# A change to a kernel

A Trainium2 kernel in raw Bass. Each change is traced through the code before it is run; then its result is given, and at the end why.

## The inputs

From the reference program:

~~~python
D_MODEL = 1024
BATCH = 1
SEQ = 512
DEPTH = 1
NSA_HEADS = 8
NSA_KV_GROUPS = 2
NSA_HEAD_DIM = 64
CMP_LEN = 32
CMP_STRIDE = 16
CMP_HIDDEN = 256
SEL_BLOCK = 64
SEL_TOPK = 16
WINDOW = 512
MLA_HEADS = 8
MLA_NOPE = 64
MLA_ROPE = 32
MLA_V = 64
MLA_Q_RANK = 384
MLA_KV_RANK = 256
ROPE_THETA = 10000.0
D_FF = 4 * D_MODEL
Q_BLOCK = 128
EPS = 1e-6
FORCE_BONUS = 1000.0
NSA_HG = NSA_HEADS // NSA_KV_GROUPS
NSA_Q_DIM = NSA_HEADS * NSA_HEAD_DIM
NSA_KV_DIM = NSA_KV_GROUPS * NSA_HEAD_DIM
IN_SPLITS = (NSA_Q_DIM, NSA_KV_DIM, NSA_KV_DIM, NSA_KV_DIM, NSA_KV_DIM, NSA_KV_DIM, NSA_KV_DIM,
             3 * NSA_HEADS, MLA_Q_RANK, MLA_KV_RANK, MLA_ROPE, D_MODEL, D_MODEL)
IN_DIM = sum(IN_SPLITS)
MIX_WIDTH = D_MODEL
M_HEADS = 4
M_HEAD_DIM = (MIX_WIDTH // 2) // M_HEADS
M_WIDTH = M_HEADS * M_HEAD_DIM
CONV_WIDTH = 4
CHUNK = 64
D_HEADS = 4
D_HEAD_DIM = (MIX_WIDTH // 2) // (2 * D_HEADS)
D_WIDTH = D_HEADS * 2 * D_HEAD_DIM
P_HEADS = 8
N_KEYS = 128
P_TOPK = 16
def setup_inputs(seed=0):
    out = dict(first_inputs(seed))
    for name, value in second_inputs(seed + 1).items():
        if name != "x":
            out[name + "_2"] = value
    return out
def setup_inputs(seed=0):
    import zlib
    import numpy as np
    out = dict(_drawn_inputs(seed))
    spreads = {}
    factors = {'b_ada': 3.286,
     'g_mix': 4.855,
     'pe_ck': 8.0,
     'w_ck1': 2.669,
     'pe_cv': 6.224,
     'g_cq': 8.0,
     'g_ckv': 8.0,
     'ada_b_2': 3.416,
     'norm1_g_2': 8.0,
     'conv_b_2': 25.184,
     'mlstm_norm_g_2': 8.0,
     'lambda_q1_2': 3.866,
     'lambda_k1_2': 3.61,
     'lambda_q2_2': 4.738,
     'lambda_k2_2': 4.072,
     'diff_norm_g_2': 8.0,
     'norm2_g_2': 8.0,
     'peer_w_query_2': 3.432,
     'peer_sub_keys_2': 3.425,
     'peer_u_2': 3.867,
     'peer_v_2': 3.453,
     'final_g_2': 8.416}
    for name, (base, spread) in spreads.items():
        noise = np.random.default_rng([zlib.crc32(name.encode()), seed]).standard_normal(out[name].shape)
        drawn = base * np.exp(spread * noise) if base else spread * noise
        out[name] = __import__('jax').numpy.asarray(drawn.astype(out[name].dtype))
    for name, factor in factors.items():
        out[name] = (out[name] * factor).astype(out[name].dtype)
    return out
~~~

## The kernel

This version passes the check below. Parts that the changes do not touch are left out, as marked.

~~~python
from contextlib import ExitStack
import numpy as np
import concourse.bass as bass
from concourse import mybir
ALU = mybir.AluOpType
ACT = mybir.ActivationFunctionType
AXX = mybir.AxisListType.X
F32 = mybir.dt.float32
U32 = mybir.dt.uint32
P = 128
D = 1024
S = 512
T = S // P
KD = D // P
FF = 4 * D
EPS = 1e-6
BIG = 1e30
NH, NG, HG, DH = 8, 2, 4, 64
NC = S // 16 - 1
CMP_END0, CMP_STRIDE = 31, 16
MLA_SCALE = 96.0 ** -0.5
NSA_SCALE = 64.0 ** -0.5
MH = 4
PH, PK, NKEY = 8, 16, 128
NEXP = NKEY * NKEY
NSLOT = PH * PK
GRP = 8
BLK = 4096
MLA_FENCE = 7
STREAM = [
    ("in1", [(4, 4)] * 3 + [(6, 6)]), ("uq", [(8, 8)]), ("ukv", [(8, 8)]),
    ("ck", [(1, 0)]), ("cv", [(1, 0)]), ("gab", [(4, 4)] * 4), ("on", [(8, 8)]), ("om", [(8, 8)]), ("out1", [(4, 4)] * 2), ("fc1", [(4, 4)] * 8),
    ("fc2", [(1, 1)] * 8), ("in2", [(4, 4)] * 5 + [(1, 1)] + [(4, 4)] * 2), ("out2", [(4, 4)] * 2), ("pq", [(4, 4)] * 4),
    ("sk", [(T, 0)]),
]
BLOCK0, MM0, EV0, MM_THROUGH = {}, {}, {}, []
_b = _m = _e = 0
for _name, _blocks in STREAM:
    BLOCK0[_name], MM0[_name], EV0[_name] = _b, _m, _e
# ... lines 40 to 42 left out
NBLK = _b
PARAMS = [("c", 8), ("b_ada", 48), ("g_mix", 8), ("g_mlp", 8), ("g_cq", 3), ("g_ckv", 2), ("c2", 8),
# ... lines 45 to 50 left out
NPRM = _o
CONSTS = [("ident", 128), ("mask", 512), ("rope", 512), ("sel", 512), ("iota", 16)]
# ... lines 53 to 56 left out
NCST = _o
NORMS = [("x", 8), ("cq", 3), ("ckv", 2), ("mid", 8), ("fin", 8), ("n1", 8), ("n2", 8)]
# ... lines 59 to 62 left out
def build(nc, ap, out):
    with ExitStack() as ctx:
        def sb(name, shape, dt=F32):
            return ctx.enter_context(nc.sbuf_tensor(name, shape, dt))
        def sem(name):
            return ctx.enter_context(nc.semaphore(name))
        PS = ctx.enter_context(nc.psum_tensor("PS", [P, 8, 512], F32))
        ring = [sb(f"ring{i}", [P, BLK]) for i in range(2)]
        xT = sb("xT", [P, KD, S])
        hT = sb("hT", [P, KD, S])
# ... lines 73 to 75 left out
        sq = sb("sq", [P, 2, S])
        rstd = sb("rstd", [P, S])
        modc = sb("modc", [P, 48])
        modc2 = sb("modc2", [P, 48])
        scl = sb("scl", [P, 16])
        smalls = sb("smalls", [P, 512])
        ARENA = 32100
        arena = sb("arena", [P, ARENA])
        def area(kib, *dims, parts=P):
            n = int(np.prod(dims))
            o = int(kib * 256)
            assert o + n <= ARENA, (kib, dims)
            a = arena[0:parts, o:o + n]
            if len(dims) == 2:
                return a.rearrange("p (a b) -> p a b", a=dims[0])
            if len(dims) == 3:
                return a.rearrange("p (a b c) -> p a b c", a=dims[0], b=dims[1])
            return a
# ... lines 94 to 96 left out
        def const(name, rows=slice(0, P)):
            return cst[rows, CCOL[name]:CCOL[name] + dict(CONSTS)[name]]
        ident = const("ident")
# ... lines 100 to 133 left out
        abc = area(91, 4, S)
        abcm = area(99, 4, S)
        catT = hT
        pq = area(0, 16, S)
        sc = area(32, 16, NKEY)
        sc2 = area(40, 16, NKEY)
        cand = area(48, PH, PK * PK)
        cand2 = area(56, PH, PK * PK)
        oneh = area(64, NSLOT, PK)
        oneh2 = area(72, NSLOT, PK)
        xtok = area(80, T, D)
        h2tok = area(96, T, D)
        eidx = area(112, T, NSLOT).bitcast(U32)
        gate = area(114, T, NSLOT)
        dots = area(116, NSLOT)
        wexp = area(117, T, NSLOT)
        tkv = area(119, 16, PK)
        tki = area(120, 16, PK).bitcast(U32)
        tkf = area(121, 16, PK)
        fpos = area(122, NSLOT).bitcast(U32)
        fpi = area(122.5, NSLOT).bitcast(U32)
        fpf = area(123, NSLOT)
        fval = area(123.5, NSLOT)
        selv = area(124, 2, NSLOT)
        sm8 = area(125, 4, PH)
        ubuf = area(0, GRP, D)
        acc = area(32, 2, D)
        g2row = area(40, D)
        fgrow = area(44, D)
        def small(a, n, rows=slice(0, P)):
            return smalls[rows, a:a + n]
        hid = small(0, 124)
# ... lines 166 to 176 left out
        w8 = small(68, 8)
# ... lines 178 to 181 left out
        w_loaded = [sem("w_loaded0"), sem("w_loaded1")]
        mm_done = sem("mm_done")
        evac = sem("evac")
# ... lines 185 to 193 left out
            def __init__(self, eng, s):
                self.eng, self.s, self.n = eng, s, 0
# ... lines 196 to 202 left out
            def wait(self):
                self.eng.wait_ge(self.s, self.n)
        fences = {}
        def fence(eng, name):
            k = fences[name] = fences.get(name, 0) + 1
            eng.drain().then_inc(stage_done, 1)
            eng.wait_ge(stage_done, 3 * k)
        def tile(i):
            return slice(i * P, (i + 1) * P)
        def bank(b, n=512, rows=slice(0, P)):
            return PS[rows, b, 0:n]
        def block_arrived(pe, n):
            pe.wait_ge(w_loaded[n % 2], 16 * (n // 2 + 1))
        def norm_act(act, name, src, n, dst=None, shift=None):
            b, k = NORM0[name]
            for c in range(n):
                if b + c >= 2:
                    act.wait_ge(nrm_mm, b + c - 1)
                act.activation(sq[:, c % 2, :], src(c), ACT.Square).then_inc(nrm_sq, 1)
            act.wait_ge(nrm_ms, k + 1)
            act.activation(rstd[:, :], rstd[:, :], ACT.Sqrt).then_inc(nrm_rt, 1)
            if shift is not None:
                for c in range(n):
                    act.wait_ge(nrm_h, b + c + 1)
                    act.activation(dst(c), dst(c), ACT.Identity, bias=shift(c))
        def norm_pe(pe, name, n):
            b, k = NORM0[name]
            if k:
                pe.wait_ge(nrm_ms, k)
            for c in range(n):
                pe.wait_ge(nrm_sq, b + c + 1)
                pe.matmul(bank(7), ones[:, :], sq[:, c % 2, :], start=(c == 0), stop=(c == n - 1)).then_inc(nrm_mm, 1)
        def norm_dve(dve, own, name, src, n, dst, gain):
            b, k = NORM0[name]
            dve.wait_ge(nrm_mm, b + n)
            if b:
                dve.wait_ge(nrm_h, b)
            dve.tensor_scalar(rstd[:, :], bank(7), 1.0 / (n * P), EPS, ALU.mult, ALU.add).then_inc(nrm_ms, 1)
            dve.wait_ge(nrm_rt, k + 1)
            own(dve.reciprocal(rstd[:, :], rstd[:, :]))
            for c in range(n):
                dve.scalar_tensor_tensor(out=dst(c), in0=src(c), scalar=gain(c), in1=rstd[:, :],
                                         op0=ALU.mult, op1=ALU.mult).then_inc(nrm_h, 1)
# ... lines 246 to 267 left out
        def chunk_pe(pe, name, j, lhs, rhs, dst=None, n=512):
            if j >= 2:
                pe.wait_ge(evac, EV0[name] + j - 1)
            o = bank(j % 2, n) if dst is None else dst
            for a, (l, r) in enumerate(zip(lhs, rhs)):
                ins = pe.matmul(o, l, r, start=(a == 0), stop=(a == len(lhs) - 1))
            ins.then_inc(mm_done, 1)
        def layer_pe(pe, name, nblk, kc, act_in):
            per = BLK // kc // P
            for n in range(nblk):
# ... lines 278 to 280 left out
                for m in range(per):
                    chunk_pe(pe, name, n * per + m, [w[:, k, m * P:(m + 1) * P] for k in range(kc)],
                             [act_in(k) for k in range(kc)])
        def layer_pe_loop(pe, name, nblk, kc, act_in):
            per = BLK // kc // P
            with pe.Fori(0, nblk // 2) as i:
                for s in range(2):
                    pe.wait_ge(w_loaded[s], i * 16 + 16 * (BLOCK0[name] // 2 + 1))
                    w = ring[s][:, :].rearrange("p (k m) -> p k m", k=kc)
                    for m in range(per):
                        j = s * per + m
                        pe.wait_ge(evac, i * (2 * per) + EV0[name] + j - 1)
                        for k in range(kc):
                            ins = pe.matmul(bank(j % 2), w[:, k, m * P:(m + 1) * P], act_in(k),
                                            start=(k == 0), stop=(k == kc - 1))
                        ins.then_inc(mm_done, 1)
        class Attention:
            def __init__(self, name, units, kind, n_tok_cols=512):
# ... lines 299 to 312 left out
            def pe(self, pe):
                U = self.units
# ... lines 315 to 349 left out
            def act(self, act):
                U = self.units
# ... lines 352 to 379 left out
            def dve(self, dve, own):
                U = self.units
# ... lines 382 to 420 left out
        def nsa_units():
            U = []
# ... lines 423 to 460 left out
        def mla_units():
            U = []
# ... lines 463 to 470 left out
        def diff_units():
            U = []
# ... lines 473 to 482 left out
        def mlstm_units():
            U = []
# ... lines 485 to 504 left out
        def per_head(a, n, w):
            return a.unsqueeze(2).to_broadcast([P, n, w])
        def heads(a, n):
            return a.rearrange("p (h d) -> p h d", h=n)
# ... lines 509 to 576 left out
        fc_sq = sem("fc_squared")
        cv_sum = sem("conv_summed")
        gr, gr_x = sem("gate_rows"), sem("gate_rows_abs")
        dot_cp, w_cp = sem("dots_copied"), sem("weights_copied")
        gr_act = sem("gate_rows_act")
        gr_pe = sem("gate_rows_pe")
        lam_s, lam_e = sem("lam_sums"), sem("lam_exps")
        silu_c = sem("silu_c")
        tt_pe, tt_ev = sem("token_turned"), sem("token_copied")
        pk_ev, pk_top = sem("peer_scores_copied"), sem("peer_scores_used")
        pk_mx, pk_ex = sem("peer_gate_max"), sem("peer_gate_exp")
        u_land = [sem(f"landed{j}") for j in range(GRP)]
        u_used = sem("slots_used")
        idx_cp, pool_step = sem("idx_copied"), sem("pool_step")
        top_done = sem("top_done")
        gl_done, fin_ms, fin_rt, fin_ok = (sem(n) for n in (
            "gelu_done", "final_ms", "final_root", "final_ready"))
        g2_pe, g2_ev = sem("g2_pe"), sem("g2_ev")
        block = ctx.enter_context(nc.Block())
        @block.sync
        def _(sp):
            for n in range(NBLK):
                if n >= 2:
                    sp.wait_ge(mm_done, MM_THROUGH[n - 2])
                sp.dma_start(ring[n % 2][:, :], ap["wstream"][n]).then_inc(w_loaded[n % 2], 16)
            for t in range(T):
                sp.wait_ge(fin_ok, t + 1)
                sp.dma_start(out[t * P:(t + 1) * P, :], acc[:, 0, :]).then_inc(stored, 16)
            sp.wait_ge(stored, 16 * T)
        @block.tensor
        def _(pe):
# ... lines 608 to 732 left out
            fence(pe, "pe")
            norm_pe(pe, "n2", KD)
            fence(pe, "pe")
            layer_pe_loop(pe, "pq", 4, KD, lambda k: hT[:, k, :])
            fence(pe, "pe")
            for b in range(16):
                src = xT if b < 8 else hT
                t, half = (b % 8) // 2, b % 2
                if b >= 4:
                    pe.wait_ge(tt_ev, b - 3)
                for c in range(4):
                    ins = pe.transpose(PS[:, b % 4, tile(c)], src[:, 4 * half + c, tile(t)], ident)
                ins.then_inc(tt_pe, 1)
            for k in range(KD):
                ins = pe.matmul(PS[:, 4 + k // 4, tile(k % 4)], modc2[:, 40 + k:41 + k].to_broadcast([P, P]), ident,
                                start=True, stop=True)
            ins.then_inc(g2_pe, 1)
            fence(pe, "pe")
            block_arrived(pe, BLOCK0["sk"])
            w = ring[BLOCK0["sk"] % 2][:, 0:16 * NKEY].rearrange("p (c n) -> p c n", c=16)
            for t in range(T):
                if t > 0:
                    pe.wait_ge(pk_ev, t)
                for c in range(16):
                    ins = pe.matmul(PS[:, c // 4, tile(c % 4)], pq[:, c, tile(t)], w[:, c, :], start=True, stop=True)
                ins.then_inc(mm_done, 1)
        @block.scalar
        def _(act):
            own = Own(act, act_own)
            for dst, src in ((prm[:, :], ap["params"]), (xT[:, :, :], ap["xT"]), (cst[:, :], ap["consts"])):
                act.dma_start(dst, src).then_inc(loaded, 16)
            for dst, src in ((alibi, ap["alibi"]), (biasc, ap["biasc"])):
                act.dma_start(dst, src).then_inc(tables, 16)
            act.wait_ge(loaded, 48)
            act.activation(scl[:, 8:16], prow("c2"), ACT.Silu).then_inc(silu_c, 1)
# ... lines 768 to 841 left out
            act.activation(grow[0:4, 6, :], grow[0:4, 5, :], ACT.Copy, scale=-1.0).then_inc(gr_act, 1)
            act.activation(grow[0:4, 7, :], grow[0:4, 3, :], ACT.Exp, scale=-1.0).then_inc(gr_act, 1)
            act.wait_ge(gr_pe, 1)
            act.activation(abc, PS[:, 0:4, :], ACT.Copy).then_inc(gr_act, 1)
            act.wait_ge(gr_pe, 2)
            act.activation(tok8, PS[:, 4, 0:32], ACT.Copy)
            act.wait_ge(lam_s, 1)
            act.activation(lamc[:, 2:4], lamc[:, 0:2], ACT.Exp).then_inc(lam_e, 1)
            fence(act, "act")
            mls.act(act)
            fence(act, "act")
            dif.act(act)
            fence(act, "act")
            fence(act, "act")
            norm_act(act, "n2", lambda c: xT[:, c, :], KD, lambda c: hT[:, c, :], lambda c: modc2[:, 24 + c:25 + c])
            fence(act, "act")
            with act.Fori(0, 2) as i:
                for j in range(8):
                    act.wait_ge(mm_done, i * 8 + (MM0["pq"] + j + 1))
                    act.activation(pq[:, bass.ds(i * 8 + j, 1), :].rearrange("p a n -> p (a n)"), bank(j % 2),
                                   ACT.Copy).then_inc(evac, 1)
            fence(act, "act")
            for b in range(16):
                act.wait_ge(tt_pe, b + 1)
                dst = xtok if b < 8 else h2tok
                act.activation(dst[:, (b % 8) // 2, (b % 2) * 512:(b % 2 + 1) * 512], bank(b % 4), ACT.Copy).then_inc(tt_ev, 1)
            fence(act, "act")
            for t in range(T):
                act.wait_ge(mm_done, MM0["sk"] + t + 1)
                if t > 0:
                    act.wait_ge(pk_top, t)
                act.activation(sc.rearrange("p (a b) n -> p a (b n)", a=4), PS[:, 0:4, :], ACT.Copy).then_inc(pk_ev, 1)
                act.wait_ge(pk_mx, t + 1)
                act.activation(gate[:, t, :], gate[:, t, :], ACT.Exp).then_inc(pk_ex, 1)
            act.wait_ge(g2_pe, 1)
            act.wait_ge(top_done, T)
            act.activation(g2row.rearrange("p (a b) -> p a b", a=2), PS[:, 4:6, :], ACT.Copy).then_inc(g2_ev, 1)
            act.dma_start(fgrow, ap["fgrow"]).then_inc(g2_ev, 16)
            for t in range(T):
                act.wait_ge(dot_cp, NSLOT // GRP * (t + 1) + 1)
                act.activation(dots, dots, ACT.Gelu).then_inc(gl_done, 1)
                act.wait_ge(fin_ms, t + 1)
                act.activation(ssf[:, 0:1], ssf[:, 0:1], ACT.Sqrt).then_inc(fin_rt, 1)
        @block.vector
        def _(dve):
# ... lines 887 to 1041 left out
                                         op0=ALU.add, op1=ALU.mult))
            norm_dve(dve, own, "n2", lambda c: xT[:, c, :], KD, lambda c: hT[:, c, :], lambda c: scl[:, c:c + 1])
            fence(dve, "dve")
            fence(dve, "dve")
            fence(dve, "dve")
            def top16(src, src2, val, idx):
                own(dve.max(val[:, 0:8], src))
                own(dve.max_index(idx[:, 0:8], val[:, 0:8], src))
                own(dve.match_replace(src2, val[:, 0:8], src, -3e38))
                own(dve.max(val[:, 8:16], src2))
                own(dve.max_index(idx[:, 8:16], val[:, 8:16], src2))
            for t in range(T):
                dve.wait_ge(pk_ev, t + 1)
                for c in range(16):
                    top16(sc[:, c, :], sc2[:, c, :], tkv[:, c, :], tki[:, c, :])
                dve.tensor_copy(tkf, tki).then_inc(pk_top, 1)
                dve.wait_ge(pk_top, t + 1)
                for h in range(PH):
                    own(dve.tensor_tensor(cand[:, h, :].rearrange("p (a b) -> p a b", a=PK),
                                          tkv[:, 2 * h, :].unsqueeze(2).to_broadcast([P, PK, PK]),
                                          tkv[:, 2 * h + 1, :].unsqueeze(1).to_broadcast([P, PK, PK]), ALU.add))
                    top16(cand[:, h, :], cand2[:, h, :], fval[:, PK * h:PK * h + PK], fpos[:, PK * h:PK * h + PK])
                for half in range(2):
                    if half == 0:
                        own(dve.tensor_scalar(fpi, fpos, 4, None, ALU.logical_shift_right))
                    else:
                        own(dve.tensor_scalar(fpi, fpos, 15, None, ALU.bitwise_and))
                    own(dve.tensor_copy(fpf, fpi))
                    own(dve.tensor_tensor(oneh, fpf.unsqueeze(2).to_broadcast([P, NSLOT, PK]),
                                          const("iota").unsqueeze(1).to_broadcast([P, NSLOT, PK]), ALU.is_equal))
                    keys = tkf.rearrange("p (h a) k -> p h a k", a=2)[:, :, half, :]
                    for h in range(PH):
                        own(dve.tensor_tensor(oneh2[:, PK * h:PK * h + PK, :], oneh[:, PK * h:PK * h + PK, :],
                                              keys[:, h, :].unsqueeze(1).to_broadcast([P, PK, PK]), ALU.mult))
                    own(dve.tensor_reduce(selv[:, half, :], oneh2, AXX, ALU.add))
                own(dve.scalar_tensor_tensor(out=fpf, in0=selv[:, 0, :], scalar=float(NKEY), in1=selv[:, 1, :],
                                             op0=ALU.mult, op1=ALU.add))
                own(dve.tensor_copy(eidx[:, t, :], fpf))
                f3 = fval.rearrange("p (h k) -> p h k", h=PH)
                g3 = gate[:, t, :].rearrange("p (h k) -> p h k", h=PH)
                dve.tensor_tensor(g3, f3, f3[:, :, 0:1].to_broadcast([P, PH, PK]), ALU.subtract).then_inc(pk_mx, 1)
                dve.wait_ge(pk_ex, t + 1)
                own(dve.tensor_reduce(sm8[:, 0, :], g3, AXX, ALU.add))
                own(dve.reciprocal(sm8[:, 1, :], sm8[:, 0, :]))
                dve.tensor_tensor(g3, g3, sm8[:, 1, :].unsqueeze(2).to_broadcast([P, PH, PK]), ALU.mult).then_inc(top_done, 1)
                dve.wait_ge(top_done, t + 1)
            NI = NSLOT // GRP
            dve.sem_inc(u_used, GRP)
            dve.sem_inc(dot_cp, 1)
            for t in range(T):
                base = 2 * t * NI
                with dve.Fori(0, NI) as i:
                    for j in range(GRP):
                        dve.wait_ge(u_land[j], i * 16 + 16 * (base + 1))
                        if j == 0:
                            dve.wait_ge(dot_cp, i + (NI * t + 1))
                        dve.tensor_tensor_reduce(ubuf[:, j, :], ubuf[:, j, :], h2tok[:, t, :], 1.0, 0.0,
                                                 ALU.mult, ALU.add, dots8[:, j:j + 1]).then_inc(u_used, 1)
                    dve.wait_ge(u_used, i * GRP + GRP * (base + 2))
                    dve.tensor_copy(dots[:, bass.ds(i * GRP, GRP)], dots8).then_inc(dot_cp, 1)
                dve.wait_ge(gl_done, t + 1)
                own(dve.tensor_tensor(wexp[:, t, :], dots, gate[:, t, :], ALU.mult))
                if t > 0:
                    dve.wait_ge(stored, 16 * t)
                own(dve.memset(acc, 0.0))
                vb = base + NI
                with dve.Fori(0, NI) as i:
                    dve.wait_ge(u_used, i * GRP + GRP * (vb + 1))
                    dve.tensor_copy(w8, wexp[:, t, bass.ds(i * GRP, GRP)]).then_inc(w_cp, 1)
                    dve.wait_ge(w_cp, i + (NI * t + 1))
                    for j in range(GRP):
                        dve.wait_ge(u_land[j], i * 16 + 16 * (vb + 1))
                        if j >= 2:
                            dve.wait_ge(u_used, i * GRP + (GRP * (vb + 1) + j - 1))
                        dve.scalar_tensor_tensor(out=acc[:, j % 2, :], in0=ubuf[:, j, :], scalar=w8[:, j:j + 1],
                                                 in1=acc[:, j % 2, :], op0=ALU.mult, op1=ALU.add).then_inc(u_used, 1)
                dve.wait_ge(u_used, GRP * (vb + NI + 1))
                if t == 0:
                    dve.wait_ge(g2_ev, 17)
                a0, a1, x = acc[:, 0, :], acc[:, 1, :], xtok[:, t, :]
                own(dve.tensor_tensor(a0, a0, a1, ALU.add))
                own(dve.tensor_tensor(a0, a0, g2row, ALU.mult))
                own(dve.tensor_tensor(a0, a0, x, ALU.add))
                own(dve.tensor_tensor_reduce(a1, a0, a0, 1.0, 0.0, ALU.mult, ALU.add, ssf[:, 1:2]))
                dve.tensor_scalar(ssf[:, 0:1], ssf[:, 1:2], 1.0 / D, EPS, ALU.mult, ALU.add).then_inc(fin_ms, 1)
                dve.wait_ge(fin_rt, t + 1)
# ... lines 1128 to 1131 left out
        def _(pool):
            for n in range(24):
                if n == 12:
                    pool.wait_ge(stage_done, 3 * MLA_FENCE)
                if n >= 2:
                    pool.wait_ge(ada_summed, n - 1)
                pool.dma_start(adaw[n % 2], ap["ada"][n]).then_inc(ada_loaded[n % 2], 16)
            NI = NSLOT // GRP
            pool.wait_ge(top_done, T)
            for ph in range(2 * T):
                t, table = ph // 2, ap["peer_u"] if ph % 2 == 0 else ap["peer_v"]
                with pool.Fori(0, NI) as i:
                    for half in range(2):
                        a, b = half * GRP // 2, (half + 1) * GRP // 2
                        pool.wait_ge(u_used, i * GRP + (GRP * NI * ph + b))
                        pool.sem_inc(pool_step, 1)
                        pool.tensor_copy(idx8[:, a:b], eidx[:, t, bass.ds(i * GRP + a, b - a)]).then_inc(idx_cp, 1)
                        pool.wait_ge(idx_cp, i * 2 + (2 * NI * ph + half + 1))
                        pool.sem_inc(pool_step, 1)
                        for j in range(a, b):
                            pool.indirect_dma_start(ubuf[:, j, :], None, table,
                                                    bass.IndirectOffsetOnAxis(ap=idx8[:, j:j + 1], axis=0))\
                                .then_inc(u_land[j], 16)
def lay_out(inp):
    f32 = np.float32
    w = {k: np.asarray(v) for k, v in inp.items()}
    w = {k: (v[0] if k not in ("g_final", "final_g_2") else v) for k, v in w.items()}
    def kparts(m, k):
        return m.reshape(k, P, m.shape[1]).transpose(1, 0, 2)
    def block(m, k):
        b = np.zeros((P, BLK), f32)
        b[:, :k * m.shape[1]] = kparts(m, k).reshape(P, -1)
        return b
    def blocks(m, k, width):
        return [block(m[:, i:i + width], k) for i in range(0, m.shape[1], width)]
    def swap(m):
        return np.concatenate([m[:, 16:32], m[:, 0:16]], axis=1)
    wi = w["w_in"]
    q, kc, vc, ks, vs, kw, vw, zg, qd, kvd, kr, ga, gb = np.split(
        wi, np.cumsum([512, 128, 128, 128, 128, 128, 128, 24, 384, 256, 32, D]).tolist(), axis=1)
# ... lines 1172 to 1181 left out
    keys = w["peer_sub_keys_2"].transpose(3, 0, 1, 2).reshape(P, 16 * NKEY)
    ada = blocks(w["w_ada"], KD, 512) + blocks(w["ada_w_2"], KD, 512)
    stream = (
# ... lines 1185 to 1188 left out
        + [block(w["w_o_nsa"], 4), block(w["w_o_mla"], 4)] + blocks(w["w_out"], KD, 512)
        + blocks(w["w_fc1"], KD, 512) + blocks(w["w_fc2"], 32, P)
        + [block(m, KD) for m in (mq, mk, mo, dq, dk, gates, mv, dv)] + blocks(w["w_out_2"], KD, 512)
        + blocks(w["peer_w_query_2"], KD, 512) + [np.concatenate([keys, np.zeros((P, BLK - 16 * NKEY), f32)], axis=1)])
    assert len(stream) == NBLK
    def cols(v):
        return v.reshape(-1, P).T
    def rows(v, at):
        a = np.zeros((P, 1), f32)
        a[at:at + len(v), 0] = v
        return a
# ... lines 1200 to 1209 left out
    return {
        "wstream": np.stack(stream), "ada": np.stack(ada), "params": np.concatenate([params[n] for n, _ in PARAMS], axis=1),
        "xT": w["x"].T.reshape(KD, P, S).transpose(1, 0, 2), "fgrow": np.broadcast_to(w["final_g_2"], (P, D)),
        "peer_u": w["peer_u_2"], "peer_v": w["peer_v_2"],
    }
def shape_tables():
    f32 = np.float32
# ... lines 1217 to 1235 left out
def kernel(**inputs):
# ... lines 1237 to 1240 left out
    ap = {n: nc.dram_tensor("in_" + n, a.shape, mybir.dt.from_np(a.dtype), kind="ExternalInput").ap() for n, a in arrays.items()}
    out = nc.dram_tensor("result", (S, D), F32, kind="ExternalOutput").ap()
# ... lines 1243 to 1246 left out
~~~

## The check

Each version is built for the chip and then run in the instruction-level simulator with its race detector on. The run must end, and the outputs must be finite and agree with the reference within bounds. A version can fail by a data race, a semaphore race, a deadlock, NaN or inf, wrong values, a read of memory that it has not written, or a refusal by the build. The simulator fills memory that was never written with NaN and refuses most reads of bytes that still belong to an earlier tile.

## Change 1, to the kernel above

~~~diff
--- before.py
+++ after.py
@@ -30,8 +30,8 @@
 STREAM = [
     ("in1", [(4, 4)] * 3 + [(6, 6)]), ("uq", [(8, 8)]), ("ukv", [(8, 8)]),
     ("ck", [(1, 0)]), ("cv", [(1, 0)]), ("gab", [(4, 4)] * 4), ("on", [(8, 8)]), ("om", [(8, 8)]), ("out1", [(4, 4)] * 2), ("fc1", [(4, 4)] * 8),
-    ("fc2", [(1, 1)] * 8), ("in2", [(4, 4)] * 5 + [(1, 1)] + [(4, 4)] * 2), ("out2", [(4, 4)] * 2), ("pq", [(4, 4)] * 4),
-    ("sk", [(T, 0)]),
+    ("fc2", [(1, 1)] * 8), ("in2", [(4, 4)] * 5 + [(1, 1)] + [(4, 4)] * 2), ("out2", [(4, 4)] * 2),
+    ("pqa", [(4, 4)] * 4), ("pqb", [(4, 4)] * 4),
 ]
 BLOCK0, MM0, EV0, MM_THROUGH = {}, {}, {}, []
 _b = _m = _e = 0
@@ -134,15 +134,16 @@
         abc = area(91, 4, S)
         abcm = area(99, 4, S)
         catT = hT
-        pq = area(0, 16, S)
-        sc = area(32, 16, NKEY)
-        sc2 = area(40, 16, NKEY)
+        pqt = area(0, 16, S)
+        skw = area(32, 16, NKEY)
+        sc = area(40, 16, NKEY)
         cand = area(48, PH, PK * PK)
-        cand2 = area(56, PH, PK * PK)
-        oneh = area(64, NSLOT, PK)
-        oneh2 = area(72, NSLOT, PK)
-        xtok = area(80, T, D)
-        h2tok = area(96, T, D)
+        oneh = area(48, NSLOT, PK)
+        h2tok = area(56, 2, D)
+        ubuf = area(64, GRP, D)
+        acc = area(96, 2, D)
+        diag = area(104, GRP, P)
+        fgrow = area(108, D)
         eidx = area(112, T, NSLOT).bitcast(U32)
         gate = area(114, T, NSLOT)
         dots = area(116, NSLOT)
@@ -156,10 +157,8 @@
         fval = area(123.5, NSLOT)
         selv = area(124, 2, NSLOT)
         sm8 = area(125, 4, PH)
-        ubuf = area(0, GRP, D)
-        acc = area(32, 2, D)
-        g2row = area(40, D)
-        fgrow = area(44, D)
+        g2row = sq
+        zeros = rstd[:, 0:P]
         def small(a, n, rows=slice(0, P)):
             return smalls[rows, a:a + n]
         hid = small(0, 124)
@@ -281,7 +280,7 @@
                 for m in range(per):
                     chunk_pe(pe, name, n * per + m, [w[:, k, m * P:(m + 1) * P] for k in range(kc)],
                              [act_in(k) for k in range(kc)])
-        def layer_pe_loop(pe, name, nblk, kc, act_in):
+        def layer_pe_loop(pe, name, nblk, kc, act_in, n=512):
             per = BLK // kc // P
             with pe.Fori(0, nblk // 2) as i:
                 for s in range(2):
@@ -291,7 +290,7 @@
                         j = s * per + m
                         pe.wait_ge(evac, i * (2 * per) + EV0[name] + j - 1)
                         for k in range(kc):
-                            ins = pe.matmul(bank(j % 2), w[:, k, m * P:(m + 1) * P], act_in(k),
+                            ins = pe.matmul(bank(j % 2, n), w[:, k, m * P:(m + 1) * P], act_in(k),
                                             start=(k == 0), stop=(k == kc - 1))
                         ins.then_inc(mm_done, 1)
         class Attention:
@@ -577,7 +576,11 @@
         fc_sq = sem("fc_squared")
         cv_sum = sem("conv_summed")
         gr, gr_x = sem("gate_rows"), sem("gate_rows_abs")
-        dot_cp, w_cp = sem("dots_copied"), sem("weights_copied")
+        dot_cp = sem("dots_copied")
+        sk_loaded, sk_done = sem("subkeys_loaded"), sem("subkey_scores")
+        wexp_ok, diag_ok, pe_used = sem("expert_weights"), sem("diagonals"), sem("slots_used_pe")
+        v_sum, x_turned, tile_read = sem("v_summed"), sem("x_turned"), sem("tile_read")
+        zero_ok = sem("zeros_ready")
         gr_act = sem("gate_rows_act")
         gr_pe = sem("gate_rows_pe")
         lam_s, lam_e = sem("lam_sums"), sem("lam_exps")
@@ -598,7 +601,8 @@
             for n in range(NBLK):
                 if n >= 2:
                     sp.wait_ge(mm_done, MM_THROUGH[n - 2])
-                sp.dma_start(ring[n % 2][:, :], ap["wstream"][n]).then_inc(w_loaded[n % 2], 16)
+                src = n if n < BLOCK0["pqb"] else n - 4
+                sp.dma_start(ring[n % 2][:, :], ap["wstream"][src]).then_inc(w_loaded[n % 2], 16)
             for t in range(T):
                 sp.wait_ge(fin_ok, t + 1)
                 sp.dma_start(out[t * P:(t + 1) * P, :], acc[:, 0, :]).then_inc(stored, 16)
@@ -733,29 +737,75 @@
             fence(pe, "pe")
             norm_pe(pe, "n2", KD)
             fence(pe, "pe")
-            layer_pe_loop(pe, "pq", 4, KD, lambda k: hT[:, k, :])
-            fence(pe, "pe")
-            for b in range(16):
-                src = xT if b < 8 else hT
-                t, half = (b % 8) // 2, b % 2
-                if b >= 4:
-                    pe.wait_ge(tt_ev, b - 3)
+            pe.wait_ge(sk_loaded, 16)
+            def sub_scores(t, c):
+                h = c // 2
+                o = PS[:, 2 + h % 4, tile(2 * (h // 4) + c % 2)]
+                return pe.matmul(o, pqt[:, c, tile(t)], skw[:, c, :], start=True, stop=True)
+            def turn(src, t, half, b):
                 for c in range(4):
-                    ins = pe.transpose(PS[:, b % 4, tile(c)], src[:, 4 * half + c, tile(t)], ident)
-                ins.then_inc(tt_pe, 1)
+                    ins = pe.transpose(PS[:, b, tile(c)], src[:, 4 * half + c, tile(t)], ident)
+                return ins
+            for j in range(20):
+                n, m = j // 4, j % 4
+                if j < 16:
+                    g = BLOCK0["pqa"] + n
+                    if m == 0:
+                        block_arrived(pe, g)
+                        w = ring[g % 2][:, :].rearrange("p (k m) -> p k m", k=KD)
+                    chunk_pe(pe, "pqa", j, [w[:, k, tile(m)] for k in range(KD)], [hT[:, k, 0:256] for k in range(KD)], n=256)
+                if 3 <= j < 19 and j % 2 == 1:
+                    pe.wait_ge(evac, EV0["pqa"] + j - 1)
+                    sub_scores(0, j - 3)
+                    sub_scores(0, j - 2).then_inc(sk_done, 1)
+            for b in range(4):
+                if b >= 2:
+                    pe.wait_ge(tt_ev, b - 1)
+                turn(hT, b // 2, b % 2, 6 + b % 2).then_inc(tt_pe, 1)
+            pe.wait_ge(tt_ev, 4)
             for k in range(KD):
-                ins = pe.matmul(PS[:, 4 + k // 4, tile(k % 4)], modc2[:, 40 + k:41 + k].to_broadcast([P, P]), ident,
+                ins = pe.matmul(PS[:, 6 + k // 4, tile(k % 4)], modc2[:, 40 + k:41 + k].to_broadcast([P, P]), ident,
                                 start=True, stop=True)
             ins.then_inc(g2_pe, 1)
-            fence(pe, "pe")
-            block_arrived(pe, BLOCK0["sk"])
-            w = ring[BLOCK0["sk"] % 2][:, 0:16 * NKEY].rearrange("p (c n) -> p c n", c=16)
+            def scores_of(t):
+                pe.wait_ge(pk_ev, PH - 1 + t)
+                for c in range(16):
+                    ins = sub_scores(t, c)
+                ins.then_inc(sk_done, 1)
+            scores_of(1)
+            layer_pe_loop(pe, "pqb", 4, KD, lambda k: hT[:, k, 256:512], n=256)
+            pe.wait_ge(evac, EV0["pqb"] + 16)
+            scores_of(2)
             for t in range(T):
                 if t > 0:
-                    pe.wait_ge(pk_ev, t)
-                for c in range(16):
-                    ins = pe.matmul(PS[:, c // 4, tile(c % 4)], pq[:, c, tile(t)], w[:, c, :], start=True, stop=True)
-                ins.then_inc(mm_done, 1)
+                    pe.wait_ge(tile_read, t)
+                    if t + 1 < T:
+                        for half in range(2):
+                            ins = turn(hT, t + 1, half, half)
+                        ins.then_inc(tt_pe, 1)
+                        pe.wait_ge(tt_ev, 4 + t)
+                for half in range(2):
+                    ins = turn(xT, t, half, half)
+                ins.then_inc(x_turned, 1)
+                if t == 0:
+                    pe.wait_ge(g2_ev, 1)
+                    pe.wait_ge(zero_ok, 1)
+                for b in range(2):
+                    pe.matmul(bank(6 + b), zeros, xT[:, b, :], start=True, stop=False)
+                for r in range(NSLOT // GRP):
+                    for q in range(GRP // 2):
+                        n = (t * (NSLOT // GRP) + r) * (GRP // 2) + q
+                        pe.wait_ge(diag_ok, n + 1)
+                        pe.wait_ge(u_land[2 * q + 1], 16 * ((2 * t + 1) * (NSLOT // GRP) + r + 1))
+                        for b in range(2):
+                            ins = pe.matmul(bank(6 + b), diag[:, n % GRP, :], ubuf[:, 2 * q + 1, b * 512:(b + 1) * 512],
+                                            start=False, stop=False)
+                        ins.then_inc(pe_used, 2)
+                for b in range(2):
+                    ins = pe.matmul(bank(6 + b), zeros, xT[:, b, :], start=False, stop=True)
+                ins.then_inc(v_sum, 1)
+                if t == 0:
+                    scores_of(3)
         @block.scalar
         def _(act):
             own = Own(act, act_own)
@@ -852,34 +902,58 @@
             fence(act, "act")
             dif.act(act)
             fence(act, "act")
+            act.dma_start(skw, ap["subkeys"]).then_inc(sk_loaded, 16)
+            act.dma_start(fgrow, ap["fgrow"]).then_inc(g2_ev, 16)
             fence(act, "act")
             norm_act(act, "n2", lambda c: xT[:, c, :], KD, lambda c: hT[:, c, :], lambda c: modc2[:, 24 + c:25 + c])
             fence(act, "act")
+            for j in range(20):
+                if j < 16:
+                    act.wait_ge(mm_done, MM0["pqa"] + j + 1)
+                    act.activation(pqt[:, j, 0:256], bank(j % 2, 256), ACT.Copy).then_inc(evac, 1)
+                if j >= 4 and j % 2 == 0:
+                    h = (j - 4) // 2
+                    act.wait_ge(sk_done, h + 1)
+                    act.activation(sc[:, 2 * h:2 * h + 2, :].rearrange("p a n -> p (a n)"),
+                                   PS[:, 2 + h % 4, (h // 4) * 256:(h // 4 + 1) * 256], ACT.Copy).then_inc(pk_ev, 1)
+            for b in range(4):
+                act.wait_ge(tt_pe, b + 1)
+                act.activation(h2tok[:, b // 2, (b % 2) * 512:(b % 2 + 1) * 512], bank(6 + b % 2), ACT.Copy).then_inc(tt_ev, 1)
+            act.wait_ge(g2_pe, 1)
+            act.activation(g2row[:, :, :], PS[:, 6:8, :], ACT.Copy).then_inc(g2_ev, 1)
+            act.wait_ge(pk_mx, 1)
+            act.activation(gate[:, 0, :], gate[:, 0, :], ACT.Exp).then_inc(pk_ex, 1)
+            def copy_scores(t):
+                act.wait_ge(sk_done, PH + t)
+                act.wait_ge(pk_top, t)
+                act.activation(sc.rearrange("p (a b c) n -> p b a (c n)", a=2, b=4),
+                               PS[:, 2:6, :].rearrange("p b (a n) -> p b a n", a=2), ACT.Copy).then_inc(pk_ev, 1)
+            copy_scores(1)
             with act.Fori(0, 2) as i:
                 for j in range(8):
-                    act.wait_ge(mm_done, i * 8 + (MM0["pq"] + j + 1))
-                    act.activation(pq[:, bass.ds(i * 8 + j, 1), :].rearrange("p a n -> p (a n)"), bank(j % 2),
+                    act.wait_ge(mm_done, i * 8 + (MM0["pqb"] + j + 1))
+                    act.activation(pqt[:, bass.ds(i * 8 + j, 1), 256:512].rearrange("p a n -> p (a n)"), bank(j % 2, 256),
                                    ACT.Copy).then_inc(evac, 1)
-            fence(act, "act")
-            for b in range(16):
-                act.wait_ge(tt_pe, b + 1)
-                dst = xtok if b < 8 else h2tok
-                act.activation(dst[:, (b % 8) // 2, (b % 2) * 512:(b % 2 + 1) * 512], bank(b % 4), ACT.Copy).then_inc(tt_ev, 1)
-            fence(act, "act")
             for t in range(T):
-                act.wait_ge(mm_done, MM0["sk"] + t + 1)
-                if t > 0:
-                    act.wait_ge(pk_top, t)
-                act.activation(sc.rearrange("p (a b) n -> p a (b n)", a=4), PS[:, 0:4, :], ACT.Copy).then_inc(pk_ev, 1)
-                act.wait_ge(pk_mx, t + 1)
-                act.activation(gate[:, t, :], gate[:, t, :], ACT.Exp).then_inc(pk_ex, 1)
-            act.wait_ge(g2_pe, 1)
-            act.wait_ge(top_done, T)
-            act.activation(g2row.rearrange("p (a b) -> p a b", a=2), PS[:, 4:6, :], ACT.Copy).then_inc(g2_ev, 1)
-            act.dma_start(fgrow, ap["fgrow"]).then_inc(g2_ev, 16)
-            for t in range(T):
+                if 0 < t < T - 1:
+                    act.wait_ge(tt_pe, 4 + t)
+                    act.activation(h2tok[:, (t + 1) % 2, :].rearrange("p (a n) -> p a n", a=2), PS[:, 0:2, :],
+                                   ACT.Copy).then_inc(tt_ev, 1)
                 act.wait_ge(dot_cp, NSLOT // GRP * (t + 1) + 1)
                 act.activation(dots, dots, ACT.Gelu).then_inc(gl_done, 1)
+                act.wait_ge(wexp_ok, t + 1)
+                for r in range(NSLOT // GRP):
+                    for q in range(GRP // 2):
+                        n = (t * (NSLOT // GRP) + r) * (GRP // 2) + q
+                        if n >= GRP:
+                            act.wait_ge(pe_used, GRP + 2 * (n - GRP + 1))
+                        e = r * GRP + 2 * q + 1
+                        act.activation(diag[:, n % GRP, :], ident, ACT.Copy, scale=wexp[:, t, e:e + 1]).then_inc(diag_ok, 1)
+                    if r == 11 and t < T - 2:
+                        copy_scores(t + 2)
+                if t < T - 1:
+                    act.wait_ge(pk_mx, t + 2)
+                    act.activation(gate[:, t + 1, :], gate[:, t + 1, :], ACT.Exp).then_inc(pk_ex, 1)
                 act.wait_ge(fin_ms, t + 1)
                 act.activation(ssf[:, 0:1], ssf[:, 0:1], ACT.Sqrt).then_inc(fin_rt, 1)
         @block.vector
@@ -1042,86 +1116,108 @@
                                          op0=ALU.add, op1=ALU.mult))
             norm_dve(dve, own, "n2", lambda c: xT[:, c, :], KD, lambda c: hT[:, c, :], lambda c: scl[:, c:c + 1])
             fence(dve, "dve")
-            fence(dve, "dve")
-            fence(dve, "dve")
-            def top16(src, src2, val, idx):
+            dve.memset(zeros, 0.0).then_inc(zero_ok, 1)
+            def top16(src, val, idx):
                 own(dve.max(val[:, 0:8], src))
                 own(dve.max_index(idx[:, 0:8], val[:, 0:8], src))
-                own(dve.match_replace(src2, val[:, 0:8], src, -3e38))
-                own(dve.max(val[:, 8:16], src2))
-                own(dve.max_index(idx[:, 8:16], val[:, 8:16], src2))
-            for t in range(T):
-                dve.wait_ge(pk_ev, t + 1)
-                for c in range(16):
-                    top16(sc[:, c, :], sc2[:, c, :], tkv[:, c, :], tki[:, c, :])
-                dve.tensor_copy(tkf, tki).then_inc(pk_top, 1)
-                dve.wait_ge(pk_top, t + 1)
+                own(dve.match_replace(src, val[:, 0:8], src, -3e38))
+                own(dve.max(val[:, 8:16], src))
+                own(dve.max_index(idx[:, 8:16], val[:, 8:16], src))
+            def pick_head(t, h):
+                dve.wait_ge(pk_ev, h + 1 if t == 0 else PH + t)
+                for c in (2 * h, 2 * h + 1):
+                    top16(sc[:, c, :], tkv[:, c, :], tki[:, c, :])
+                own(dve.tensor_tensor(cand[:, h, :].rearrange("p (a b) -> p a b", a=PK),
+                                      tkv[:, 2 * h, :].unsqueeze(2).to_broadcast([P, PK, PK]),
+                                      tkv[:, 2 * h + 1, :].unsqueeze(1).to_broadcast([P, PK, PK]), ALU.add))
+                top16(cand[:, h, :], fval[:, PK * h:PK * h + PK], fpos[:, PK * h:PK * h + PK])
+            def pick_half(t, half):
+                if half == 0:
+                    dve.tensor_copy(tkf, tki).then_inc(pk_top, 1)
+                    dve.wait_ge(pk_top, t + 1)
+                    own(dve.tensor_scalar(fpi, fpos, 4, None, ALU.logical_shift_right))
+                else:
+                    own(dve.tensor_scalar(fpi, fpos, 15, None, ALU.bitwise_and))
+                own(dve.tensor_copy(fpf, fpi))
+                own(dve.tensor_tensor(oneh, fpf.unsqueeze(2).to_broadcast([P, NSLOT, PK]),
+                                      const("iota").unsqueeze(1).to_broadcast([P, NSLOT, PK]), ALU.is_equal))
+                keys = tkf.rearrange("p (h a) k -> p h a k", a=2)[:, :, half, :]
                 for h in range(PH):
-                    own(dve.tensor_tensor(cand[:, h, :].rearrange("p (a b) -> p a b", a=PK),
-                                          tkv[:, 2 * h, :].unsqueeze(2).to_broadcast([P, PK, PK]),
-                                          tkv[:, 2 * h + 1, :].unsqueeze(1).to_broadcast([P, PK, PK]), ALU.add))
-                    top16(cand[:, h, :], cand2[:, h, :], fval[:, PK * h:PK * h + PK], fpos[:, PK * h:PK * h + PK])
-                for half in range(2):
-                    if half == 0:
-                        own(dve.tensor_scalar(fpi, fpos, 4, None, ALU.logical_shift_right))
-                    else:
-                        own(dve.tensor_scalar(fpi, fpos, 15, None, ALU.bitwise_and))
-                    own(dve.tensor_copy(fpf, fpi))
-                    own(dve.tensor_tensor(oneh, fpf.unsqueeze(2).to_broadcast([P, NSLOT, PK]),
-                                          const("iota").unsqueeze(1).to_broadcast([P, NSLOT, PK]), ALU.is_equal))
-                    keys = tkf.rearrange("p (h a) k -> p h a k", a=2)[:, :, half, :]
-                    for h in range(PH):
-                        own(dve.tensor_tensor(oneh2[:, PK * h:PK * h + PK, :], oneh[:, PK * h:PK * h + PK, :],
-                                              keys[:, h, :].unsqueeze(1).to_broadcast([P, PK, PK]), ALU.mult))
-                    own(dve.tensor_reduce(selv[:, half, :], oneh2, AXX, ALU.add))
+                    own(dve.tensor_tensor(oneh[:, PK * h:PK * h + PK, :], oneh[:, PK * h:PK * h + PK, :],
+                                          keys[:, h, :].unsqueeze(1).to_broadcast([P, PK, PK]), ALU.mult))
+                own(dve.tensor_reduce(selv[:, half, :], oneh, AXX, ALU.add))
+            def pick_experts(t):
                 own(dve.scalar_tensor_tensor(out=fpf, in0=selv[:, 0, :], scalar=float(NKEY), in1=selv[:, 1, :],
                                              op0=ALU.mult, op1=ALU.add))
                 own(dve.tensor_copy(eidx[:, t, :], fpf))
                 f3 = fval.rearrange("p (h k) -> p h k", h=PH)
                 g3 = gate[:, t, :].rearrange("p (h k) -> p h k", h=PH)
                 dve.tensor_tensor(g3, f3, f3[:, :, 0:1].to_broadcast([P, PH, PK]), ALU.subtract).then_inc(pk_mx, 1)
+            def pick_gates(t):
+                g3 = gate[:, t, :].rearrange("p (h k) -> p h k", h=PH)
                 dve.wait_ge(pk_ex, t + 1)
                 own(dve.tensor_reduce(sm8[:, 0, :], g3, AXX, ALU.add))
                 own(dve.reciprocal(sm8[:, 1, :], sm8[:, 0, :]))
                 dve.tensor_tensor(g3, g3, sm8[:, 1, :].unsqueeze(2).to_broadcast([P, PH, PK]), ALU.mult).then_inc(top_done, 1)
                 dve.wait_ge(top_done, t + 1)
+            for h in range(PH):
+                pick_head(0, h)
+            pick_half(0, 0)
+            pick_half(0, 1)
+            pick_experts(0)
+            pick_gates(0)
             NI = NSLOT // GRP
+            side = {0: (0,), 2: (1,), 4: (2,), 5: (3,), 6: (4,), 7: (5,), 8: (6,), 9: (7,)}
             dve.sem_inc(u_used, GRP)
+            dve.sem_inc(pe_used, GRP)
             dve.sem_inc(dot_cp, 1)
             for t in range(T):
                 base = 2 * t * NI
+                dve.wait_ge(tt_ev, 4 if t < 2 else 3 + t)
                 with dve.Fori(0, NI) as i:
                     for j in range(GRP):
                         dve.wait_ge(u_land[j], i * 16 + 16 * (base + 1))
                         if j == 0:
                             dve.wait_ge(dot_cp, i + (NI * t + 1))
-                        dve.tensor_tensor_reduce(ubuf[:, j, :], ubuf[:, j, :], h2tok[:, t, :], 1.0, 0.0,
+                        dve.tensor_tensor_reduce(ubuf[:, j, :], ubuf[:, j, :], h2tok[:, t % 2, :], 1.0, 0.0,
                                                  ALU.mult, ALU.add, dots8[:, j:j + 1]).then_inc(u_used, 1)
                     dve.wait_ge(u_used, i * GRP + GRP * (base + 2))
                     dve.tensor_copy(dots[:, bass.ds(i * GRP, GRP)], dots8).then_inc(dot_cp, 1)
-                dve.wait_ge(gl_done, t + 1)
-                own(dve.tensor_tensor(wexp[:, t, :], dots, gate[:, t, :], ALU.mult))
                 if t > 0:
                     dve.wait_ge(stored, 16 * t)
                 own(dve.memset(acc, 0.0))
+                dve.wait_ge(gl_done, t + 1)
+                dve.tensor_tensor(wexp[:, t, :], dots, gate[:, t, :], ALU.mult).then_inc(wexp_ok, 1)
+                dve.wait_ge(wexp_ok, t + 1)
                 vb = base + NI
-                with dve.Fori(0, NI) as i:
-                    dve.wait_ge(u_used, i * GRP + GRP * (vb + 1))
-                    dve.tensor_copy(w8, wexp[:, t, bass.ds(i * GRP, GRP)]).then_inc(w_cp, 1)
-                    dve.wait_ge(w_cp, i + (NI * t + 1))
-                    for j in range(GRP):
-                        dve.wait_ge(u_land[j], i * 16 + 16 * (vb + 1))
-                        if j >= 2:
-                            dve.wait_ge(u_used, i * GRP + (GRP * (vb + 1) + j - 1))
-                        dve.scalar_tensor_tensor(out=acc[:, j % 2, :], in0=ubuf[:, j, :], scalar=w8[:, j:j + 1],
-                                                 in1=acc[:, j % 2, :], op0=ALU.mult, op1=ALU.add).then_inc(u_used, 1)
+                for r in range(NI):
+                    for q in range(GRP // 2):
+                        dve.wait_ge(u_land[2 * q], 16 * (vb + r + 1))
+                        dve.wait_ge(u_used, GRP * (vb + 1 + r) + 2 * (q - 1))
+                        e = r * GRP + 2 * q
+                        dve.scalar_tensor_tensor(out=acc[:, q % 2, :], in0=ubuf[:, 2 * q, :], scalar=wexp[:, t, e:e + 1],
+                                                 in1=acc[:, q % 2, :], op0=ALU.mult, op1=ALU.add).then_inc(u_used, 2)
+                    if t < T - 1:
+                        for h in side.get(r, ()):
+                            pick_head(t + 1, h)
+                        if r in (10, 12):
+                            pick_half(t + 1, (r - 10) // 2)
+                        if r == 13:
+                            pick_experts(t + 1)
+                        if r == 15:
+                            pick_gates(t + 1)
                 dve.wait_ge(u_used, GRP * (vb + NI + 1))
                 if t == 0:
                     dve.wait_ge(g2_ev, 17)
-                a0, a1, x = acc[:, 0, :], acc[:, 1, :], xtok[:, t, :]
+                a0, a1 = acc[:, 0, :], acc[:, 1, :]
+                h0, g2 = a0.rearrange("p (a n) -> p a n", a=2), g2row[:, :, :]
                 own(dve.tensor_tensor(a0, a0, a1, ALU.add))
-                own(dve.tensor_tensor(a0, a0, g2row, ALU.mult))
-                own(dve.tensor_tensor(a0, a0, x, ALU.add))
+                dve.wait_ge(v_sum, t + 1)
+                own(dve.tensor_tensor(h0, h0, PS[:, 6:8, :], ALU.add))
+                own(dve.tensor_tensor(h0, h0, g2, ALU.mult))
+                dve.wait_ge(x_turned, t + 1)
+                dve.tensor_tensor(h0, h0, PS[:, 0:2, :], ALU.add).then_inc(tile_read, 1)
+                dve.wait_ge(tile_read, t + 1)
                 own(dve.tensor_tensor_reduce(a1, a0, a0, 1.0, 0.0, ALU.mult, ALU.add, ssf[:, 1:2]))
                 dve.tensor_scalar(ssf[:, 0:1], ssf[:, 1:2], 1.0 / D, EPS, ALU.mult, ALU.add).then_inc(fin_ms, 1)
                 dve.wait_ge(fin_rt, t + 1)
@@ -1137,12 +1233,17 @@
                     pool.wait_ge(ada_summed, n - 1)
                 pool.dma_start(adaw[n % 2], ap["ada"][n]).then_inc(ada_loaded[n % 2], 16)
             NI = NSLOT // GRP
-            pool.wait_ge(top_done, T)
             for ph in range(2 * T):
                 t, table = ph // 2, ap["peer_u"] if ph % 2 == 0 else ap["peer_v"]
+                if ph % 2 == 0:
+                    pool.wait_ge(top_done, t + 1)
+                    pool.wait_ge(pe_used, GRP * (t * NI + 1))
                 with pool.Fori(0, NI) as i:
                     for half in range(2):
                         a, b = half * GRP // 2, (half + 1) * GRP // 2
+                        if ph % 2 == 1:
+                            pool.wait_ge(pe_used, i * GRP + (GRP * NI * t + b))
+                            pool.sem_inc(pool_step, 1)
                         pool.wait_ge(u_used, i * GRP + (GRP * NI * ph + b))
                         pool.sem_inc(pool_step, 1)
                         pool.tensor_copy(idx8[:, a:b], eidx[:, t, bass.ds(i * GRP + a, b - a)]).then_inc(idx_cp, 1)
@@ -1189,8 +1290,8 @@
         + [block(w["w_o_nsa"], 4), block(w["w_o_mla"], 4)] + blocks(w["w_out"], KD, 512)
         + blocks(w["w_fc1"], KD, 512) + blocks(w["w_fc2"], 32, P)
         + [block(m, KD) for m in (mq, mk, mo, dq, dk, gates, mv, dv)] + blocks(w["w_out_2"], KD, 512)
-        + blocks(w["peer_w_query_2"], KD, 512) + [np.concatenate([keys, np.zeros((P, BLK - 16 * NKEY), f32)], axis=1)])
-    assert len(stream) == NBLK
+        + blocks(w["peer_w_query_2"], KD, 512))
+    assert len(stream) == BLOCK0["pqb"]
     def cols(v):
         return v.reshape(-1, P).T
     def rows(v, at):
@@ -1210,7 +1311,7 @@
     return {
         "wstream": np.stack(stream), "ada": np.stack(ada), "params": np.concatenate([params[n] for n, _ in PARAMS], axis=1),
         "xT": w["x"].T.reshape(KD, P, S).transpose(1, 0, 2), "fgrow": np.broadcast_to(w["final_g_2"], (P, D)),
-        "peer_u": w["peer_u_2"], "peer_v": w["peer_v_2"],
+        "subkeys": keys.reshape(P, 16, NKEY), "peer_u": w["peer_u_2"], "peer_v": w["peer_v_2"],
     }
 def shape_tables():
     f32 = np.float32
~~~

### Trace

1. The hunks in order.
- `STREAM`: `sk` goes, `pq` becomes `pqa` and `pqb`, four blocks each.
- Arena map: new `pqt`, `skw`, `sc`, `cand`/`oneh`, two-slot `h2tok`, `ubuf`, `acc`, `diag`, `fgrow`; `g2row = sq`, `zeros = rstd[:, 0:P]`.
- `layer_pe_loop`: a width `n`.
- Semaphores: `w_cp` goes; `sk_loaded`, `sk_done`, `wexp_ok`, `diag_ok`, `pe_used`, `v_sum`, `x_turned`, `tile_read`, `zero_ok` come.
- sync: `pqb` blocks are fetched again from `n - 4`.
- PE: scores on banks 2 to 5, turns on 6/7 and 0/1, odd expert slots summed on 6/7.
- ACT: early DMAs of `skw` and `fgrow`, new copies, `diag`.
- DVE: in-place `top16`, next tile's picking interleaved, even slots only.
- Pool: per-tile `top_done`, `pe_used` waits.
- Host: `subkeys` input, stream shortened.

2. Blocks. Counts are 4+1+1+1+1+4+1+1+2+8+8+8+2 = 42, so `pqa` is 42..45 and `pqb` 46..49. `len(stream) == BLOCK0["pqb"]` is 46, and 46 - 4 = 42 is the first query block. 46 is even, so `ring[s]` and `16 * (BLOCK0[name] // 2 + 1)` in the loop match.

3. Arena. In KiB: `pqt` 0–32, `skw` 32–40, `sc` 40–48, `cand`/`oneh` 48–56, `h2tok` 56–64, `ubuf` 64–96, `acc` 96–104, `diag` 104–108, `fgrow` 108–112, `eidx` from 112. Only `cand` and `oneh` overlap; `pick_half` runs after all eight `pick_head` calls and each step that touches them goes through `own`. The early DMAs fall between two fences where left-out code runs; what DVE touches there is not shown.

4. Fences. After norm n2 each of PE, ACT and DVE now has one `fence` where it had three, so the count 3k stays matched. The lost fences guarded `rstd` and `sq`: the remaining fence drains the norm's readers before `dve.memset(zeros, 0.0)`, and PE waits `zero_ok`. `g2row` over `sq` is written after the same fence.

5. First half of the scores. At j=3 PE waits evac EV0+2, so `pqt` 0 and 1 exist, then writes bank 2. At j=11 head 4 returns to bank 2 after evac EV0+10; ACT issues head 0's copy in its j=4 trip, before evac of j=5. At j=17 evac EV0+16 covers c=14, 15. ACT at j=18 waits `sk_done` 8, given by PE at j=17. Nothing waits in a cycle.

6. Later scores. `scores_of(1)` waits `pk_ev` 8, `scores_of(2)` 9, `scores_of(3)` 10. `copy_scores(1)` gives 9 after `pk_top` 1; `copy_scores(2)`, at t=0 r=11, waits `pk_top` 2, which DVE gives at r=10. DVE's r=10 needs only earlier PE rounds, whose `diag` ACT has already issued. Picking tile 2 waits `pk_ev` 10. The rearrangement with a=2, b=4, c=2 agrees with `2 + h % 4` and `2 * (h // 4)`.

7. Ring of expert rows. After i value rounds PE has 8+8i on `pe_used`, DVE 8 more per round on `u_used`. Pool's half 0 of trip i needs 8i+4 (plus 128t), meaning slots 0–3 of the prior trip are read; half 1 needs 8i+8. Trip 15 of t=0 asks 124 and 128. Even phases wait `GRP * (t * NI + 1)`, all of the previous tile. PE's `u_land` target 16·((2t+1)·16+r+1) equals DVE's. DVE's opening `sem_inc(pe_used, GRP)` precedes `wexp_ok`, hence every PE increment of that semaphore.

8. Accumulation. The DVE wait with q=0 asks 8(vb+1+r)-2, so the previous even-parity pair has finished. On PE, `start=True` by `zeros` clears each bank once; later matmuls use `start=False`, which the Trainium skill's PSUM page states will add where the bit is set. DVE reads 6:8 after `v_sum`, with one PSUM input, and `tile_read` gates the next tile's restart.

9. `h2tok`. At t=1 PE turns tile 2 after `tile_read` 1, ACT waits `tt_pe` 5, DVE waits `tt_ev` 5 at t=2. Slot 0's readers for tile 0 finished before `tile_read` 1. For t=2 the counts are 6 and 6.

10. Can `g2_ev` be mistaken? ACT now issues `act.dma_start(fgrow, ap["fgrow"]).then_inc(g2_ev, 16)` before norm n2, long ahead of `act.activation(g2row[:, :, :], PS[:, 6:8, :], ACT.Copy).then_inc(g2_ev, 1)`. PE has a new wait, `pe.wait_ge(g2_ev, 1)`, meant for that copy before the `zeros` matmuls overwrite banks 6 and 7. The DMA alone carries the count to 16. The Trainium skill's DMA page also says that HWDGE's increment may begin to rise before any data lands. So, taken by itself, the wait can be met by either increment; the `fgrow` DMA is normally finished by then, and the wait proves nothing about the copy. Before the change the only wait was DVE's 17, which needs both, and the DMA was issued after the copy.

11. Does another line order the bank accesses? PE waits `evac, EV0["pqb"] + 16` earlier, and ACT issues those copies after the `g2row` copy on a strict FIFO queue. If finishing order follows that, the banks are not overwritten early and values stay right. The two increments, 16 from a DMA and 1 from ACT, are still unordered between themselves, and the threshold is 1.

12. Remaining places. Pool's `eidx` of tile t follows `top_done` t+1. `pick_gates(t+1)` at r=15 waits `pk_ex` t+2, which ACT gives after its last `diag`; that needs only earlier PE pairs, fed by DVE pairs already issued. `diag` reuse waits `pe_used` 8+2(n-7). `dve.wait_ge(g2_ev, 17)` still needs both increments. Operand kinds are ones that these engines take.

13. Weighing. Slots, banks and counts close; no cycle, no unwritten read and no wrong arithmetic appears. The one likely fault is the PE wait for `g2_ev` at 1, taken here as ambiguous on every schedule. The FIFO order through `evac` leaves some chance that the detector accepts it, but a semaphore race is the likelier report.

Verdict before the run: it fails with a semaphore race (chance of passing: 35 in 100).

### Result

The version passed the check.

## Why change 1 passed

A near version failed with a data race:

~~~text
PsumBankConflict: PSUM bank conflict (core 0): Activation READ(PS) and the earlier PE WRITE(PS) both use PSUM bank 2, partitions 0-31, and nothing orders them: the earlier instruction is PE instruction #2553 and engine Activation is only synchronized with PE instructions through #2543.
Prior Instruction I-3278 :  PE Matmult out=[dt.float32@PS_set+1408:[[4096, 128], [1, 128]]] in=[dt.float32@arena_set+8576:[[32100, 128], [1, 128]], dt.float32@arena_set+1536:[[32100, 128], [1, 128]]] start_tensor_calc=True stop_tensor_calc=True tile_size=(128, 128) tile_position=(0, 0)  update:S[subkey_scores]++1
[cut]
~~~

From that version to this one:

~~~diff
--- before.py
+++ after.py
@@ -740,5 +740,7 @@
             pe.wait_ge(sk_loaded, 16)
             def sub_scores(t, c):
-                return pe.matmul(PS[:, 2 + c // 4, tile(c % 4)], pqt[:, c, tile(t)], skw[:, c, :], start=True, stop=True)
+                h = c // 2
+                o = PS[:, 2 + h % 4, tile(2 * (h // 4) + c % 2)]
+                return pe.matmul(o, pqt[:, c, tile(t)], skw[:, c, :], start=True, stop=True)
             def turn(src, t, half, b):
                 for c in range(4):
@@ -914,5 +916,5 @@
                     act.wait_ge(sk_done, h + 1)
                     act.activation(sc[:, 2 * h:2 * h + 2, :].rearrange("p a n -> p (a n)"),
-                                   PS[:, 2 + h // 2, (h % 2) * 256:(h % 2 + 1) * 256], ACT.Copy).then_inc(pk_ev, 1)
+                                   PS[:, 2 + h % 4, (h // 4) * 256:(h // 4 + 1) * 256], ACT.Copy).then_inc(pk_ev, 1)
             for b in range(4):
                 act.wait_ge(tt_pe, b + 1)
@@ -925,5 +927,6 @@
                 act.wait_ge(sk_done, PH + t)
                 act.wait_ge(pk_top, t)
-                act.activation(sc.rearrange("p (a b) n -> p a (b n)", a=4), PS[:, 2:6, :], ACT.Copy).then_inc(pk_ev, 1)
+                act.activation(sc.rearrange("p (a b c) n -> p b a (c n)", a=2, b=4),
+                               PS[:, 2:6, :].rearrange("p b (a n) -> p b a n", a=2), ACT.Copy).then_inc(pk_ev, 1)
             copy_scores(1)
             with act.Fori(0, 2) as i:
~~~

The easiest break is a score bank shared by PE and ACT. In the near version, `2 + c // 4` put heads 0 and 1 both in bank 2. The message's PE write at offset 1408 is bank 2, columns 384 on, and its operand offsets 1536 and 8576 give c=3, so head 1. ACT's read is head 0's copy, since head 1's copy waits for `sk_done` 2, which this very write gives: head 0's had waited only for `mm_done` of chunk 4 and `sk_done` 1. The ten instructions after #2543, up to #2553, fit chunk 5's eight plus c=2 and c=3. PE's wait at j=5, `evac` at EV0+4, came before that copy, so nothing ordered the pair.

Here `o = PS[:, 2 + h % 4, tile(2 * (h // 4) + c % 2)]` gives heads 0 to 3 separate banks. Bank 2 returns with head 4 at j=11, behind `pe.wait_ge(evac, EV0["pqa"] + j - 1)`, ten copies. ACT issues head 0's copy in trip 4, before copy 5, and the Trainium skill's PSUM page makes ScalarE's queue strict FIFO. Columns alone do not help: that page and the message both work per bank and quadrant. `copy_scores` reads the same new layout.

Banks 6 and 7 are also safe: `pe.wait_ge(evac, EV0["pqb"] + 16)` counts ACT copies issued after the `g2row` copy.

On a chip. No chip run of this version is shown, and a pass in the simulator leaves that open.

The trace in hindsight. Step 13 went wrong, building on step 10. Taken by itself, `pe.wait_ge(g2_ev, 1)` could be met by the `fgrow` DMA alone, but it was judged likelier, without checking, that the checker reports this even where another wait already orders the copy before it. The run reported nothing. Step 11 had the answer in hand: PE passes `pe.wait_ge(evac, EV0["pqb"] + 16)` before the `zeros` matmuls, and those copies come after the `g2row` copy on ACT's FIFO queue. DVE, which does use the two results, waits for 17, which needs both increments. So the wait at 1 carries no order that the kernel relies on. Step 10's "proves nothing about the copy" stands; step 13's "ambiguous on every schedule" overlooks that the `evac` wait already orders the copy, whose increment alone meets 1, before this wait.

Step 5 visited the true risk and closed it correctly with bank 2 at j=11, but never set it out as the place that could most easily break. Step 4's "The lost fences guarded `rstd` and `sq`" is also wrong: in the old code they stood between the query matmuls, the turns and the sub-key scores, and so guarded `pq` and the reused banks; its conclusion holds, because the fence that remains follows norm n2. The passing version still has the loose wait at 1; why the detector stays silent on it is not shown.

To carry over. When PE scores and ACT copies are interleaved, check which PSUM bank each in-flight pair uses, and that the wait before a bank's reuse counts its last reader or a later compute instruction of that reader's engine; before ranking a wait as ambiguous, check whether another wait already orders before it an increment that alone meets its threshold.
